# Final normalise-and-add of the expert stage: SBUF layout, residual sum shared between TensorE and VectorE, loads and stores

A Trainium2 kernel in raw Bass, reviewed for correctness before it was run.

## The reference

~~~python
import math
import jax
import jax.numpy as jnp
from jax import lax
import numpy as np
D_MODEL = 1024
BATCH = 1
SEQ = 2048
DEPTH = 1
POOL_WINDOWS = (2, 4, 8, 16)
POOL_GROUPS = 4
POOL_GROUP_DIM = D_MODEL // 8
POOL_WIDTH = POOL_GROUPS * POOL_GROUP_DIM
HEAD_DIM = 64
ATT_PATTERNS = ((128, 1), (512, 4), (2048, 16))
HEADS_PER_GROUP = 4
N_ATT_HEADS = HEADS_PER_GROUP * len(ATT_PATTERNS)
ATT_WIDTH = N_ATT_HEADS * HEAD_DIM
ATT_OUT_WIDTH = HEADS_PER_GROUP * HEAD_DIM
ALIBI_MAX_BIAS = 8.0
ATT_BLOCK = 128
IN_WIDTH = POOL_WIDTH + 3 * ATT_WIDTH + 2 * D_MODEL
N_EXPERT_GROUPS = 4
EXPERTS_PER_GROUP = 8
N_EXPERTS = N_EXPERT_GROUPS * EXPERTS_PER_GROUP
EXPERT_TOPK = 2
D_EXPERT = D_MODEL // 2
MOE_BLOCK = 128
RMS_EPS = 1e-6
kernel_name = 'hybrid_pool_dilated_attn_hmoe_block'
def _rmsnorm(x, g):
    xf = x.astype(jnp.float32)
    y = xf * lax.rsqrt(jnp.mean(xf * xf, axis=-1, keepdims=True) + RMS_EPS)
    return (y * g.astype(jnp.float32)).astype(x.dtype)
def _alibi_slopes():
    h = jnp.arange(1, N_ATT_HEADS + 1, dtype=jnp.float32)
    return jnp.exp2(-ALIBI_MAX_BIAS * h / N_ATT_HEADS)
def _multiscale_pool(u):
    b, s, _ = u.shape
    ug = u.astype(jnp.float32).reshape(b, s, POOL_GROUPS, POOL_GROUP_DIM)
    cs = jnp.cumsum(ug, axis=1)
    t = jnp.arange(s)
    outs = []
    for g, w in enumerate(POOL_WINDOWS):
        csg = cs[:, :, g]
        lagged = jnp.pad(csg[:, : s - w], ((0, 0), (w, 0), (0, 0)))
        count = jnp.minimum(t + 1, w).astype(jnp.float32)[None, :, None]
        outs.append((csg - lagged) / count - ug[:, :, g])
    return jnp.stack(outs, axis=2).astype(u.dtype)
def _dilated_window_attention(q, k, v, window, dilation, slopes):
    b, s, h, hd = q.shape
    sub_len = s // dilation
    nb = -(-sub_len // ATT_BLOCK)
    padded = nb * ATT_BLOCK
    reach = window // dilation
    def to_sub(t):
        t = t.reshape(b, sub_len, dilation, h, hd).transpose(0, 2, 3, 1, 4)
        return jnp.pad(t, ((0, 0), (0, 0), (0, 0), (0, padded - sub_len), (0, 0)))
    def key_blocks(t):
        t = jnp.pad(t, ((0, 0), (0, 0), (0, 0), (ATT_BLOCK, 0), (0, 0)))
        t = t.reshape(b, dilation, h, nb + 1, ATT_BLOCK, hd)
        return jnp.concatenate([t[:, :, :, :-1], t[:, :, :, 1:]], axis=4)
    qb = to_sub(q).reshape(b, dilation, h, nb, ATT_BLOCK, hd)
    kb = key_blocks(to_sub(k))
    vb = key_blocks(to_sub(v))
    scores = jnp.einsum('brhnqd,brhnkd->brhnqk', qb, kb,
                        preferred_element_type=jnp.float32) * (hd ** -0.5)
    qi = jnp.arange(ATT_BLOCK)[:, None]
    ki = jnp.arange(2 * ATT_BLOCK)[None, :]
    delta = ATT_BLOCK + qi - ki
    key_sub = (jnp.arange(nb)[:, None, None] - 1) * ATT_BLOCK + ki[None]
    valid = (delta >= 0) & (delta <= reach) & (key_sub >= 0)
    bias = -slopes[:, None, None] * (delta * dilation).astype(jnp.float32)
    scores = jnp.where(valid[None, None, None], scores + bias[None, None, :, None], -jnp.inf)
    mx = jnp.max(scores, axis=-1, keepdims=True)
    p = jnp.exp(scores - mx)
    den = jnp.sum(p, axis=-1, keepdims=True)
    o = jnp.einsum('brhnqk,brhnkd->brhnqd', p, vb.astype(jnp.float32)) / den
    lse = (mx + jnp.log(den))[..., 0]
    o = o.reshape(b, dilation, h, padded, hd)[:, :, :, :sub_len]
    o = o.transpose(0, 3, 1, 2, 4).reshape(b, s, h, hd)
    lse = lse.reshape(b, dilation, h, padded)[..., :sub_len]
    lse = lse.transpose(0, 3, 1, 2).reshape(b, s, h)
    return o, lse
def _token_mixer(h, w_in, w_pool_group, pool_scale, w_branch_pool, w_branch_att, w_out):
    b, s, _ = h.shape
    proj = h @ w_in
    splits = [POOL_WIDTH, POOL_WIDTH + ATT_WIDTH, POOL_WIDTH + 2 * ATT_WIDTH,
              POOL_WIDTH + 3 * ATT_WIDTH, POOL_WIDTH + 3 * ATT_WIDTH + D_MODEL]
    u, q, k, v, gate_pool, gate_att = jnp.split(proj, splits, axis=-1)
    pooled = _multiscale_pool(u)
    pooled = jnp.einsum('bsgc,gcd->bsgd', pooled, w_pool_group).reshape(b, s, POOL_WIDTH)
    y_pool = (pooled * pool_scale) @ w_branch_pool
    q = q.reshape(b, s, N_ATT_HEADS, HEAD_DIM)
    k = k.reshape(b, s, N_ATT_HEADS, HEAD_DIM)
    v = v.reshape(b, s, N_ATT_HEADS, HEAD_DIM)
    slopes = _alibi_slopes()
    outs, lses = [], []
    for g, (window, dilation) in enumerate(ATT_PATTERNS):
        hs = slice(g * HEADS_PER_GROUP, (g + 1) * HEADS_PER_GROUP)
        o, l = _dilated_window_attention(q[:, :, hs], k[:, :, hs], v[:, :, hs],
                                         window, dilation, slopes[hs])
        outs.append(o)
        lses.append(l)
    weights = jax.nn.softmax(jnp.stack(lses, axis=0), axis=0)
    o = jnp.sum(weights[..., None] * jnp.stack(outs, axis=0), axis=0)
    y_att = o.reshape(b, s, ATT_OUT_WIDTH).astype(h.dtype) @ w_branch_att
    merged = jax.nn.sigmoid(gate_pool) * y_pool + jax.nn.sigmoid(gate_att) * y_att
    return merged @ w_out
def _hier_moe(h, w_group_router, b_group_router, w_expert_router, b_expert_router,
              w_gate, w_up, w_down):
    t_count = h.shape[0]
    hf = h.astype(jnp.float32)
    g_logits = hf @ w_group_router.astype(jnp.float32) + b_group_router.astype(jnp.float32)
    g_prob = jax.nn.softmax(g_logits, axis=-1)
    g_sel = jnp.argmax(g_logits, axis=-1)
    p_group = jnp.take_along_axis(g_prob, g_sel[:, None], axis=1)[:, 0]
    e_logits = (hf @ w_expert_router.astype(jnp.float32)
                + b_expert_router.astype(jnp.float32)).reshape(t_count, N_EXPERT_GROUPS, EXPERTS_PER_GROUP)
    e_logits = jnp.take_along_axis(e_logits, g_sel[:, None, None], axis=1)[:, 0]
    top_v, top_i = lax.top_k(e_logits, EXPERT_TOPK)
    gate_w = p_group[:, None] * jax.nn.softmax(top_v, axis=-1)
    expert_id = g_sel[:, None] * EXPERTS_PER_GROUP + top_i
    n_assign = t_count * EXPERT_TOPK
    e_a = expert_id.reshape(-1).astype(jnp.int32)
    tok_a = jnp.repeat(jnp.arange(t_count, dtype=jnp.int32), EXPERT_TOPK)
    w_a = gate_w.reshape(-1)
    order = jnp.argsort(e_a)
    e_s, tok_s, w_s = e_a[order], tok_a[order], w_a[order]
    counts = jnp.zeros((N_EXPERTS,), jnp.int32).at[e_a].add(1)
    pad_counts = ((counts + MOE_BLOCK - 1) // MOE_BLOCK) * MOE_BLOCK
    pad_end = jnp.cumsum(pad_counts)
    pad_start = pad_end - pad_counts
    raw_start = jnp.cumsum(counts) - counts
    dest = pad_start[e_s] + jnp.arange(n_assign, dtype=jnp.int32) - raw_start[e_s]
    n_blocks = -(-n_assign // MOE_BLOCK) + N_EXPERTS
    n_slots = n_blocks * MOE_BLOCK
    slot_tok = jnp.zeros((n_slots,), jnp.int32).at[dest].set(tok_s)
    slot_w = jnp.zeros((n_slots,), h.dtype).at[dest].set(w_s.astype(h.dtype))
    block_start = jnp.arange(n_blocks, dtype=jnp.int32) * MOE_BLOCK
    block_expert = jnp.minimum(jnp.searchsorted(pad_end, block_start, side='right'),
                               N_EXPERTS - 1).astype(jnp.int32)
    def run_block(args):
        tok, e = args
        xb = h[tok]
        a = xb @ w_gate[e]
        u = xb @ w_up[e]
        return (jax.nn.silu(a) * u) @ w_down[e]
    y = lax.map(run_block, (slot_tok.reshape(n_blocks, MOE_BLOCK), block_expert))
    y = y.reshape(n_slots, D_MODEL) * slot_w[:, None]
    return jnp.zeros((t_count, D_MODEL), h.dtype).at[slot_tok].add(y)
def setup_inputs(seed: int = 0) -> dict:
    key = jax.random.key(seed)
    ks = jax.random.split(key, 24)
    f32 = jnp.float32
    L, D = DEPTH, D_MODEL
    def nrm(k, shape, scale):
        return jax.random.normal(k, shape, f32) * scale
    return {
        'x': nrm(ks[0], (BATCH, SEQ, D), 1.0),
        'c': nrm(ks[1], (BATCH, D), 1.0),
        'w_ada': nrm(ks[2], (L, D, 6 * D), 0.5 * D ** -0.5),
        'b_ada': nrm(ks[3], (L, 6 * D), 0.02),
        'g_pre_mix': 1.0 + nrm(ks[4], (L, D), 0.02),
        'g_post_mix': 1.0 + nrm(ks[5], (L, D), 0.02),
        'g_pre_ffn': 1.0 + nrm(ks[6], (L, D), 0.02),
        'g_post_ffn': 1.0 + nrm(ks[7], (L, D), 0.02),
        'w_in': nrm(ks[8], (L, D, IN_WIDTH), D ** -0.5),
        'w_pool_group': nrm(ks[9], (L, POOL_GROUPS, POOL_GROUP_DIM, POOL_GROUP_DIM), POOL_GROUP_DIM ** -0.5),
        'pool_scale': 1.0 + nrm(ks[10], (L, POOL_WIDTH), 0.02),
        'w_branch_pool': nrm(ks[11], (L, POOL_WIDTH, D), POOL_WIDTH ** -0.5),
        'w_branch_att': nrm(ks[12], (L, ATT_OUT_WIDTH, D), ATT_OUT_WIDTH ** -0.5),
        'w_out': nrm(ks[13], (L, D, D), D ** -0.5),
        'w_group_router': nrm(ks[14], (L, D, N_EXPERT_GROUPS), D ** -0.5),
        'b_group_router': nrm(ks[15], (L, N_EXPERT_GROUPS), 0.01),
        'w_expert_router': nrm(ks[16], (L, D, N_EXPERTS), D ** -0.5),
        'b_expert_router': nrm(ks[17], (L, N_EXPERTS), 0.01),
        'w_exp_gate': nrm(ks[18], (L, N_EXPERTS, D, D_EXPERT), D ** -0.5),
        'w_exp_up': nrm(ks[19], (L, N_EXPERTS, D, D_EXPERT), D ** -0.5),
        'w_exp_down': nrm(ks[20], (L, N_EXPERTS, D_EXPERT, D), D_EXPERT ** -0.5),
    }
def reference(x, c, w_ada, b_ada, g_pre_mix, g_post_mix, g_pre_ffn, g_post_ffn, w_in,
              w_pool_group, pool_scale, w_branch_pool, w_branch_att, w_out,
              w_group_router, b_group_router, w_expert_router, b_expert_router,
              w_exp_gate, w_exp_up, w_exp_down):
    b, s, d = x.shape
    for layer in range(DEPTH):
        mod = jax.nn.silu(c) @ w_ada[layer] + b_ada[layer]
        sh_m, sc_m, gt_m, sh_f, sc_f, gt_f = jnp.split(mod, 6, axis=-1)
        h = _rmsnorm(x, g_pre_mix[layer]) * (1.0 + sc_m[:, None]) + sh_m[:, None]
        y = _token_mixer(h, w_in[layer], w_pool_group[layer], pool_scale[layer],
                         w_branch_pool[layer], w_branch_att[layer], w_out[layer])
        x = x + gt_m[:, None] * _rmsnorm(y, g_post_mix[layer])
        h = _rmsnorm(x, g_pre_ffn[layer]) * (1.0 + sc_f[:, None]) + sh_f[:, None]
        y = _hier_moe(h.reshape(b * s, d), w_group_router[layer], b_group_router[layer],
                      w_expert_router[layer], b_expert_router[layer],
                      w_exp_gate[layer], w_exp_up[layer], w_exp_down[layer]).reshape(b, s, d)
        x = x + gt_f[:, None] * _rmsnorm(y, g_post_ffn[layer])
    return x
_drawn_inputs = setup_inputs
def setup_inputs(seed=0):
    import zlib
    import numpy as np
    out = dict(_drawn_inputs(seed))
    spreads = {}
    factors = {'g_post_ffn': 8.0, 'b_group_router': 4.119, 'b_expert_router': 3.374}
    for name, (base, spread) in spreads.items():
        noise = np.random.default_rng([zlib.crc32(name.encode()), seed]).standard_normal(out[name].shape)
        drawn = base * np.exp(spread * noise) if base else spread * noise
        out[name] = jnp.asarray(drawn.astype(out[name].dtype))
    for name, factor in factors.items():
        out[name] = (out[name] * factor).astype(out[name].dtype)
    return out
~~~

## The kernel before

This version passed the check below.

Parts that the change does not touch are left out, as marked.

~~~python
from contextlib import ExitStack
import concourse.bass as bass
from concourse import mybir
P = 128
D = 1024
SEQ = 2048
KD = D // P
TILES = SEQ // P
TG = SEQ // 512
POOL_WINDOWS = (2, 4, 8, 16)
POOL_TILES = len(POOL_WINDOWS)
HEADS = 12
HPG = 4
DILATIONS = (1, 4, 16)
PAIRS_OF_GROUP = HPG // 2
IN_TILES = (4 * P + 3 * HEADS * 64 + 2 * D) // P
Q_TILE, K_TILE, V_TILE, GATE_TILE = 4, 10, 16, 22
EG, EPG = 4, 8
NE = EG * EPG
DE = 512
KE = DE // P
NB = 64
SUM_TILES = 20
NR = EG + NE
ADA_PAIR, ROW_PAIR, CUT_PAIR, ZERO_PAIR, QK_PAIR = 2, 11, 12, 14, 15
KP_MIX = POOL_TILES + 2
EARLY_K = 5
CUT, CUT_RAW = 512, 4
EPS = 1e-6
# ... lines 30 to 32 left out
ALU = mybir.AluOpType
ACT = mybir.ActivationFunctionType
AX = mybir.AxisListType
# ... lines 36 to 45 left out
class Scope:
# ... lines 47 to 49 left out
    def sb(self, name, shape, dt=F32):
        return self.ctx.enter_context(self.nc.sbuf_tensor(f"{self.name}_{name}", shape, dt))
    def ps(self, name, shape, dt=F32):
        return self.ctx.enter_context(self.nc.psum_tensor(f"{self.name}_{name}", shape, dt))
    def sem(self, name):
        self.sems.append(self.nc.alloc_semaphore(f"{self.name}_{name}"))
# ... lines 56 to 59 left out
def project(nc, x, c, g_pre_mix, ident, w_in, w_ada, h_hi, h_lo, proj, b_ada, gains, mod_dram, y_sum, w_branch_pool, w_branch_att, w_out,
            branch_cut, out_cut, first_qk):
    COLS, RING, XBUF, G = 2 * D, 3, 8, 2
    GROUPS, QUARTERS, WIDE = TILES // G, 4, G * P
    FIRST_GATE = GATE_TILE // 2
    X_FIRST, HALF, FOUR_UNTIL = 3, KD // 2, 24
    assert IN_TILES // 2 - FIRST_GATE == KD
    with ExitStack() as ctx:
# ... lines 68 to 104 left out
        PAIRS = IN_TILES // 2
        LATER = (KP_MIX + KD) * D // CUT
# ... lines 107 to 144 left out
        with nc.Block() as block:
# ... lines 146 to 348 left out
            def _(dve):
# ... lines 350 to 449 left out
                for j in range(first, PAIRS):
# ... lines 451 to 470 left out
                    if j == ROW_PAIR - 1:
                        dve.wait_ge(bias_loaded, 16)
                        for n in range(8):
                            cols = ds(n * 512, 512)
                            dve.wait_ge(row_summed, n + 1)
                            dve.tensor_tensor(mod_row[:, cols], psum[0:1, 0, n % TG, :], mod_row[:, cols], ALU.add).then_inc(row_added, 1)
                        dve.wait_ge(row_added, 8)
def constants(nc, ident):
    with ExitStack() as ctx:
        s = Scope(nc, ctx, "const")
        zeroed, ready = s.sem("zeroed"), s.sem("ready")
        with nc.Block() as block:
            @block.gpsimd
            def _(pool):
                pool.memset(ident[:, :], 0.0).then_inc(zeroed, 1)
                pool.wait_ge(zeroed, 1)
                pool.affine_select(out=ident[:, :], in_=ident[:, :], compare_op=ALU.not_equal, fill=1.0,
                                   base=0, pattern=[[-1, P]], channel_multiplier=1).then_inc(ready, 1)
                pool.wait_ge(ready, 1)
ROW = 66
MASKED = 1e38
def attend(nc, proj, ident, att, branch_cut, w_pool_group, pool_scale, wb_hi, wb_lo, wg, scale, pooled,
# ... lines 493 to 501 left out
    N = len(units)
# ... lines 503 to 507 left out
    RES = 6
    with ExitStack() as ctx:
# ... lines 510 to 534 left out
        def probs_dst(n, a):
            return probT[:, n % 2, a, :]
        def copy_turn(eng, copy, turn, a, dst):
            eng.wait_ge(turned[a], turn + 1)
            copy(dst, p_turn[:, a, :]).then_inc(copied[a], 1)
        def v_dst(q, half, a):
            return v[:, q % 2, ds(8 * half + 4 * a, 4), :].rearrange("p b f -> p (b f)")
        def copy_v(eng, copy, n, a):
            q = pair_of[n]
            if n in v_half_at:
                if q >= 2:
                    eng.wait_ge(weighed, last_of[q - 2] + 1)
                copy_turn(eng, copy, turn_of[n] - 1, a, v_dst(q, v_half_at[n], a))
        def copy_probs(eng, copy, n, a):
            if n >= 2:
                eng.wait_ge(weighed, n - 1)
            copy_turn(eng, copy, turn_of[n], a, probs_dst(n, a))
        with nc.Block() as block:
            @block.sync
            def _(sp):
# ... lines 555 to 565 left out
                sp.dma_start(scale[:, :], pool_scale[0].rearrange("(g p) -> p g", p=P),
                             allow_slow_non_contiguous=True).then_inc(next_loaded, 16)
                sp.dma_start(pooled[:, :, :], proj[0:POOL_TILES * P, 0:512].rearrange("(g p) t -> p g t", p=P)).then_inc(next_loaded, 16)
                sp.dma_start(wr[:, :, 0:EG], w_group_router[0].rearrange("(k p) e -> p k e", p=P)).then_inc(next_loaded, 16)
# ... lines 570 to 585 left out
                for i in range(RES):
                    sp.wait_ge(stored[i], 16 * len(range(i, N, RES)))
                sp.wait_ge(next_loaded, 16 * 7)
                sp.wait_ge(branch_loaded, 16 * 2 * KP_MIX)
# ... lines 590 to 620 left out
            def _(pe):
                def scores(n):
# ... lines 623 to 628 left out
                    for m in range(step):
                        blk = b + m
                        before = max(blk - 1, 0) if width == 2 * P else blk
                        for a in range(2):
# ... lines 633 to 638 left out
                            mm = pe.matmul(p_score[:, n % 2, a, ds(m * width, width)],
                                           qk(q, 0)[part, ds(blk * P, P)],
                                           qk(q, 1)[part, ds(before * P, width)], start=True, stop=True)
                    mm.then_inc(scored, 1)
                def turn(index, tile):
                    for a in range(2):
                        if index:
                            pe.wait_ge(copied[a], index)
                        for m in range(4):
                            tr = pe.transpose(p_turn[:, a, ds(m * P, P)], tile(a, m), ident[:, :])
# ... lines 649 to 657 left out
                def weigh(n):
# ... lines 659 to 665 left out
                    for a in range(2):
                        for m in range(step):
                            for half in range(halves):
                                blk = max(b + m + half + 1 - halves, 0)
                                mm = pe.matmul(p_out[:, n % 2, ds((m * 2 + a) * 64, 64)],
                                               probT[:, n % 2, a, ds((m * halves + half) * P, P)],
                                               v[:, q % 2, blk, ds(64 * a, 64)], start=(half == 0), stop=(half == halves - 1))
                    mm.then_inc(weighed, 1)
                scores(0)
                scores(1)
# ... lines 676 to 749 left out
def merged_tile(z, t):
    return z[:, t // 2 % 2, ds(2 * (t % 2), 2), :].rearrange("p g (k c) -> p (g k) c", c=P)
def out_tile(pe, bank, z_hi, z_lo, t, wo_hi, wo_lo, late_hi, late_lo, k, cols):
    m_hi, m_lo = merged_tile(z_hi, t)[:, k, :], merged_tile(z_lo, t)[:, k, :]
    w_hi, w_lo = (wo_hi[:, k, cols], wo_lo[:, k, cols]) if k < EARLY_K else (late_hi[:, k - EARLY_K, cols], late_lo[:, k - EARLY_K, cols])
# ... lines 755 to 757 left out
def merge(nc, proj, att, ident, w_hi, w_lo, wg, scale, pooled, z_hi, z_lo, out_cut, wo_hi, wo_lo, merged, y):
    CHUNK = 512
    CHUNKS = SEQ // CHUNK
    KP, KA = POOL_TILES, 2
    UNITS = KD * CHUNKS
    DUOS = TILES // 2
    RP, RA, BANKS = 14, 5, 4
    AHEAD = 2
    with ExitStack() as ctx:
# ... lines 767 to 803 left out
        with nc.Block() as block:
            @block.sync
            def _(sp):
# ... lines 807 to 860 left out
                for i in range(RP):
                    sp.wait_ge(m_stored[i], 16 * len(range(i, UNITS, RP)))
                sp.wait_ge(out_loaded, 32 * EARLY_K)
            @block.gpsimd
            def _(pool):
# ... lines 866 to 870 left out
                for k in range(EARLY_K, KD):
                    for i, w in enumerate((w_hi, w_lo)):
                        pool.dma_start(w[:, k - EARLY_K, :], out_cut[i, ds(k * P, P), :]).then_inc(late_loaded[k - EARLY_K], 16)
            @block.tensor
            def _(pe):
                def mix_pooled(c, groups):
                    for g in groups:
# ... lines 878 to 880 left out
                        if n >= 2:
                            pe.wait_ge(z_lo_ready, n - 1)
                        pe.matmul(z_bank(n), wg[:, g, :], pooled[:, g, :], start=True, stop=True).then_inc(z_summed, 1)
                def turn(p):
                    pe.wait_ge(o_ready, p + 1)
# ... lines 886 to 890 left out
                    tr.then_inc(o_turned, 1)
                def branch(n, index, k0, k1, in_hi, in_lo):
                    c, d = divmod(n, KD)
                    if index >= BANKS:
                        pe.wait_ge(y_taken, index - BANKS + 1)
                    cols, bank = ds(d * P, P), y_bank(index)
                    for k in range(k0, k1):
# ... lines 898 to 900 left out
                        mm = pe.matmul(bank, w_lo[:, k, cols], x_hi, start=False, stop=(k == k1 - 1))
                    mm.then_inc(y_summed, 1)
                mix_pooled(0, range(KP))
                for n, phase, d in steps_of_stage():
# ... lines 905 to 920 left out
                for ks in (range(EARLY_K), range(EARLY_K, KD)):
                    for t in range(AHEAD):
                        for half in range(2):
                            cols = ds(half * 512, 512)
                            for k in ks:
                                if k >= EARLY_K:
                                    pe.wait_ge(late_loaded[k - EARLY_K], 32)
                                out_tile(pe, y[:, t, cols], z_hi, z_lo, t, wo_hi, wo_lo, w_hi, w_lo, k, cols)
            @block.scalar
# ... lines 930 to 1036 left out
BATCH = 4
LAST = TILES - 1
def choose(dve, chain, logits, c, first, end):
# ... lines 1040 to 1066 left out
    for t in range(first, end):
        chain.link(dve.tensor_tensor(c["prefix"][:, t + 1, :], c["prefix"][:, t, :], c["both"][:, t, :], ALU.add))
def mix_out(nc, x, merged, pooled, z_hi, z_lo, wo_hi, wo_lo, late_hi, late_lo, y, mod_dram, ident, wr, rbias, x1_dram, h_dram, logits,
            choice):
    with ExitStack() as ctx:
# ... lines 1072 to 1093 left out
        with nc.Block() as block:
# ... lines 1095 to 1116 left out
            def _(act):
                act.wait_ge(eps_ready, 1)
                def split(t):
# ... lines 1120 to 1122 left out
                    nc.scalar.activation(merged_tile(z_hi, t), merged_raw(pooled, t), ACT.Copy).then_inc(m_hi_ready, 1)
                def squares(src, wait, col, squared, rooted, count):
                    act.wait_ge(*wait)
                    if count >= 3:
                        act.wait_ge(recips, max(2 * (count - 2), 3))
                    nc.scalar.activation(sq[:, :], src, ACT.Square, accum_out=ms[:, col:col + 1]).then_inc(squared, 1)
                    act.wait_ge(squared, count)
                    nc.scalar.activation(root[:, col:col + 1], ms[:, col:col + 1], ACT.Sqrt, scale=1.0 / D,
# ... lines 1131 to 1137 left out
                for t in range(1, TILES + 1):
                    if t >= 1:
# ... lines 1140 to 1142 left out
                        squares(x1[:, u % 3, :], (x1_ready, t), 2 + u % 2, x_squared, x_rooted, t)
                        act.dma_start(x1_dram[ds(u * P, P), :], x1[:, u % 3, :]).then_inc(x1_stored[u % 3], 16)
                    if 2 <= t < TILES:
                        squares_y(t)
# ... lines 1147 to 1154 left out
                for i in range(3):
                    act.wait_ge(x1_stored[i], 16 * len(range(i, TILES, 3)))
                for i in range(2):
                    act.wait_ge(h_stored[i], 16 * TILES // 2)
            @block.gpsimd
            def _(pool):
                pool.memset(eps[:, :], EPS).then_inc(eps_ready, 1)
                pool.iota(choice["iota_e"], pattern=[[1, NE]], base=0, channel_multiplier=0,
                          allow_small_or_imprecise_dtypes=True).then_inc(iota_ready, 1)
                def low(t):
                    pool.wait_ge(m_hi_ready, t - 1)
# ... lines 1166 to 1185 left out
            def _(pe):
                def product(t, half):
# ... lines 1188 to 1192 left out
                    for k in range(KD):
                        mm = out_tile(pe, bank, z_hi, z_lo, t, wo_hi, wo_lo, late_hi, late_lo, k, cols)
                    mm.then_inc(y_half, 1)
                def turn(t):
                    pe.wait_ge(h_ready, t + 1)
# ... lines 1198 to 1202 left out
                def route(t):
# ... lines 1204 to 1206 left out
                    for k in range(KD):
                        mm = pe.matmul(p_logit[:, t % 2, 0:NR], hT[:, k, :], wr[:, k, :], start=(k == 0), stop=(k == KD - 1))
                    mm.then_inc(logit_summed, 1)
                pe.sem_inc(y_half, 4)
                product(2, 0)
# ... lines 1212 to 1223 left out
            def _(dve):
                chain = Chain(dve, steps)
                def scale_y(t):
                    dve.wait_ge(y_rooted, t + 1)
                    dve.reciprocal(rstd[:, t % 2:t % 2 + 1], root[:, t % 2:t % 2 + 1]).then_inc(recips, 1)
                    dve.wait_ge(recips, 2 if t == 1 else 2 * t + 1)
                    if t >= 3:
                        dve.wait_ge(x1_stored[t % 3], 16 * (t // 3))
# ... lines 1232 to 1234 left out
                def scale_h(u):
# ... lines 1236 to 1240 left out
                    dve.reciprocal(rstd[:, col:col + 1], root[:, col:col + 1]).then_inc(recips, 1)
                    dve.wait_ge(recips, 2 * u + 2 if u else 3)
                    dve.scalar_tensor_tensor(out=h[:, u % 2, :], in0=x1[:, u % 3, :], scalar=rstd[:, col:col + 1],
                                             in1=mod[:, 2, :], op0=ALU.mult, op1=ALU.mult).then_inc(h_scaled, 1)
# ... lines 1245 to 1275 left out
                take_logits(LAST)
def load_part(eng, g, e, raw_gu, raw_d, w_gate, w_up, w_down, loaded):
    if g < GU:
        half, kp = divmod(g, 4)
# ... lines 1280 to 1286 left out
GU, PARTS = 8, 12
def x1_part(t, raw_gu, raw_d):
    return raw_gu[:, t, :, :, :].rearrange("p m k f -> p (m k f)") if t < GU else raw_d[:, t - GU, :]
def route(nc, logits, choice, ident, table, slot_rows, slot_place, slot_share, raw_gu, raw_d, w_gate, w_up, w_down):
    L, T2 = TILES, 2
    with ExitStack() as ctx:
# ... lines 1293 to 1323 left out
        with nc.Block() as block:
# ... lines 1325 to 1345 left out
            def _(pe):
                pe.wait_ge(picked, 1)
                pe.wait_ge(consts, 1)
                pe.matmul(p_total[:, 0:NE], ones[:, :], prefix[:, L, :], start=True, stop=True).then_inc(ranked, 1)
                pe.matmul(p_rank[:, :], upper[:, :], both.rearrange("p t e -> p (t e)"), start=True, stop=False)
                pe.matmul(p_rank[:, :], ones[:, :], prefix[:, 0:L, :].rearrange("p t e -> p (t e)"), start=False, stop=True
                          ).then_inc(ranked, 1)
                for n in range(T2 * L):
# ... lines 1354 to 1357 left out
                    mm = pe.matmul(p_rows[:, 0:2 * NB], is_low[:, n, :], value[:, n, :], start=(n == 0), stop=(n == T2 * L - 1))
                mm.then_inc(rows_summed, 1)
                pe.wait_ge(entries_ready, 1)
                for r in range(3):
                    mm = pe.matmul(p_table[0:1, ds(r * (NB + 1), NB + 1)], entries[:, r:r + 1], ident[0:NB + 1, 0:NB + 1],
                                   start=True, stop=True)
                mm.then_inc(table_turned, 1)
            @block.sync
            def _(sp):
                for g in range(PARTS):
                    load_part(sp, g, 0, raw_gu, raw_d, w_gate, w_up, w_down, first_loaded)
                sp.wait_ge(first_loaded, 16 * (2 * GU + KE))
            @block.scalar
            def _(act):
# ... lines 1372 to 1382 left out
            def _(dve):
# ... lines 1384 to 1418 left out
                chain.link(dve.tensor_scalar(index[:, :], flat, P - 1, None, ALU.bitwise_and))
                dve.tensor_copy(slot_low[:, :], index[:, :]).then_inc(index_ready, 1)
                dve.wait_ge(index_ready, 2)
                for c in range(T2):
# ... lines 1423 to 1438 left out
                dve.tensor_scalar(slot_rows[:, 0:NB], p_rows[:, 0:NB], -1.0, 0.0, ALU.add, ALU.max).then_inc(rows_ready, 1)
                dve.tensor_copy(slot_share[:, :], p_rows[:, ds(NB, NB)]).then_inc(rows_ready, 1)
                dve.tensor_copy(found[:, :], p_rows[:, 0:NB]).then_inc(rows_ready, 1)
                chain.link(dve.tensor_scalar(place[:, :], p_rows[:, 0:NB], 0.0, dummy[:, 0:1], ALU.is_equal, ALU.mult))
                dve.wait_ge(rows_ready, 3)
                dve.scalar_tensor_tensor(out=slot_place[:, :], in0=place[:, :], scalar=-1.0, in1=found[:, :],
                                         op0=ALU.add, op1=ALU.add).then_inc(rows_ready, 1)
                dve.wait_ge(table_turned, 1)
                chain.link(dve.tensor_copy(table[:, 0:3, :].rearrange("o r b -> o (r b)"), p_table[0:1, 0:3 * (NB + 1)]))
                dve.memset(table[:, 1, 0:1], 0).then_inc(table_ready, 1)
                dve.tensor_copy(table[:, 3, 0:1], now[0:1, NE - 1:NE]).then_inc(table_ready, 1)
                dve.wait_ge(rows_ready, 4)
                dve.wait_ge(table_ready, 2)
def experts(nc, table, slot_rows, slot_place, slot_share, ident, h_dram, raw_gu, raw_d, w_gate, w_up, w_down, y_sum, x1_dram,
            gate_dram, out):
    RING = 8
    with ExitStack() as ctx:
        s = Scope(nc, ctx, "moe")
        hi_gu, lo_gu = s.sb("hi_gu", [P, GU, 2, 2, H2], F32R), s.sb("lo_gu", [P, GU, 2, 2, H2], F32R)
        hi_d, lo_d = s.sb("hi_d", [P, KE, D], F32R), s.sb("lo_d", [P, KE, D], F32R)
        row, place, spare = s.sb("row", [P, 1], I32), s.sb("place", [P, 1], I32), s.sb("spare", [P, 1], I32)
        xg = s.sb("xg", [P, D])
        xT_hi, xT_lo = s.sb("xT_hi", [P, KD, P], F32R), s.sb("xT_lo", [P, KD, P], F32R)
        act_g = s.sb("act_g", [P, 2, H2])
        hid = s.sb("hid", [P, 2, H2])
        hT_hi, hT_lo = s.sb("hT_hi", [P, KE, P], F32R), s.sb("hT_lo", [P, KE, P], F32R)
        ys = s.sb("ys", [P, D])
        y_more = s.sb("y_more", [P, RING - 1, D])
        mod, eps = s.sb("mod", [P, D]), s.sb("eps", [P, 1])
        ms, root, rstd = s.sb("ms", [P, TILES]), s.sb("root", [P, TILES]), s.sb("rstd", [P, TILES])
        p_turn = s.ps("p_turn", [P, 2, 512])
        p_gu = s.ps("p_gu", [P, 2, 2, 512])
        p_y = s.ps("p_y", [P, 2, 512])
        part_loaded = [s.sem(f"part_loaded{g}") for g in range(PARTS)]
        hi_ready = [s.sem(f"hi_ready{g}") for g in range(PARTS)]
        lo_ready = [s.sem(f"lo_ready{g}") for g in range(PARTS)]
        used = [s.sem(f"used{g}") for g in range(PARTS)]
        turned = [s.sem(f"turned{i}") for i in range(2)]
        hi_taken = [s.sem(f"hi_taken{i}") for i in range(2)]
        lo_taken = [s.sem(f"lo_taken{i}") for i in range(2)]
        silu_ready = [s.sem(f"silu_ready{i}") for i in range(2)]
        hid_ready = [s.sem(f"hid_ready{i}") for i in range(2)]
        row_ready, row_seen, gathered, place_ready, first_ready, turn_seen, added, scattered, y_ready, x1_loaded = (s.sem(n) for n in (
            "row_ready", "row_seen", "gathered", "place_ready", "first_ready", "turn_seen", "added", "scattered", "y_ready", "x1_loaded"))
        mod_loaded, eps_ready, warmed, squared, rooted, recips, scaled, summed = (s.sem(n) for n in (
            "mod_loaded", "eps_ready", "warmed", "squared", "rooted", "recips", "scaled", "summed"))
        y_loaded = [s.sem(f"y_loaded{i}") for i in range(RING)]
        y_stored = [s.sem(f"y_stored{i}") for i in range(RING)]
        late_loaded = [s.sem(f"late_loaded{t}") for t in range(PARTS, TILES)]
        def y_tile(t):
            i = t % RING
            return y_more[:, i - 1, :] if i else ys[:, :]
        def y_landed(eng, t):
            eng.wait_ge(y_loaded[t % RING], 16 * (t // RING + 1))
        def entry(eng, r, b, top):
            return eng.value_load(table[0:1, r, ds(b, 1)], min_val=0, max_val=top)
        def by_blocks(eng, body):
            count = entry(eng, 3, 0, NB)
            with eng.Fori(0, NB) as b:
                with eng.If(b < count):
                    body(b)
            return count
        def raw_part(g):
            return raw_gu[:, g, :, :, :] if g < GU else raw_d[:, g - GU, :]
        def hi_part(g):
            return hi_gu[:, g, :, :, :] if g < GU else hi_d[:, g - GU, :]
        def lo_part(g):
            return lo_gu[:, g, :, :, :] if g < GU else lo_d[:, g - GU, :]
        def cut_high(act, g, n, b):
            act.wait_ge(part_loaded[g], (32 if g < GU else 16) * n)
            if b is not None:
                act.wait_ge(used[g], b + 1)
# ... lines 1511 to 1515 left out
            dve.tensor_tensor(lo_part(g), raw_part(g), hi_part(g), ALU.subtract).then_inc(lo_ready[g], 1)
        with nc.Block() as block:
            @block.sync
            def _(sp):
                def load(e, before):
                    for g in range(PARTS):
                        sp.wait_ge(lo_ready[g], before)
                        load_part(sp, g, e, raw_gu, raw_d, w_gate, w_up, w_down, part_loaded[g])
                for g in range(PARTS):
                    sp.sem_inc(part_loaded[g], 32 if g < GU else 16)
                def reload(b):
                    with sp.If(entry(sp, 1, b, 1) > 0):
                        load(entry(sp, 0, b, NE - 1), entry(sp, 2, b, NE))
                sp.dma_start(mod[:, :], gate_dram.partition_broadcast(P)).then_inc(mod_loaded, 16)
                count = by_blocks(sp, reload)
                cut = entry(sp, 2, NB, NE) + 1
                for g in range(PARTS):
                    sp.wait_ge(lo_ready[g], cut)
                    sp.dma_start(x1_part(g, raw_gu, raw_d), x1_dram[ds(g * P, P), :]).then_inc(x1_loaded, 16)
                def load_y(t):
                    sp.dma_start(y_tile(t), y_sum[ds(t * P, P), :]).then_inc(y_loaded[t % RING], 16)
                sp.wait_ge(added, 16 * count + 16)
                for t in range(RING):
                    load_y(t)
                for t in range(TILES):
                    sp.wait_ge(summed, t + 1)
                    sp.dma_start(out[0, ds(t * P, P), :], y_tile(t)).then_inc(y_stored[t % RING], 16)
                    if t < TILES - PARTS:
                        sp.dma_start(x1_part(t, raw_gu, raw_d), x1_dram[ds((PARTS + t) * P, P), :]).then_inc(late_loaded[t], 16)
                    if 1 <= t and t - 1 + RING < TILES:
                        sp.wait_ge(y_stored[(t - 1) % RING], 16 * ((t - 1) // RING + 1))
                        load_y(t - 1 + RING)
                for i in range(RING):
                    sp.wait_ge(y_stored[i], 16 * len(range(i, TILES, RING)))
            @block.gpsimd
            def _(pool):
                def gather(b):
                    pool.wait_ge(turned[1], 2 * b + 3)
                    pool.tensor_copy(row[:, :], slot_rows[:, ds(b, 1)]).then_inc(row_ready, 1)
                    pool.wait_ge(row_ready, b + 1)
                    pool.sem_inc(row_seen, 1)
                    pool.indirect_dma_start(out=xg[:, :], out_offset=None, in_=h_dram,
                                            in_offset=bass.IndirectOffsetOnAxis(ap=row[:, 0:1], axis=0)).then_inc(gathered, 16)
                def add_to_sum(rows):
                    pool.indirect_dma_start(out=y_sum, out_offset=bass.IndirectOffsetOnAxis(ap=rows[:, 0:1], axis=0),
                                            in_=ys[:, :], in_offset=None, compute_op=ALU.add).then_inc(added, 16)
                def scatter(b):
                    pool.wait_ge(added, 16 * b + 16)
                    pool.sem_inc(scattered, 1)
# ... lines 1565 to 1572 left out
                pool.memset(eps[:, :], EPS).then_inc(eps_ready, 1)
                pool.memset(ys[:, :], 0.0).then_inc(first_ready, 1)
                pool.iota(spare[:, :], pattern=[[0, 1]], base=SEQ, channel_multiplier=1).then_inc(first_ready, 1)
                gather(0)
# ... lines 1577 to 1581 left out
            def _(pe):
# ... lines 1583 to 1595 left out
                def block_of(b):
                    n = entry(pe, 2, b, NE) + 1
                    def gate_up(half, kp):
                        g = 4 * half + kp
                        pe.wait_ge(lo_ready[g], n)
                        for k in range(2):
                            for m in range(2):
                                mm = three(p_gu[:, half, m, 0:H2], xT_hi[:, 2 * kp + k, :], xT_lo[:, 2 * kp + k, :],
                                           hi_gu[:, g, m, k, :], lo_gu[:, g, m, k, :], kp + k == 0, kp == 3 and k == 1)
                        mm.then_inc(used[g], 1)
                    def down(k):
                        pe.wait_ge(lo_ready[GU + k], n)
                        for half in range(2):
                            cols = ds(half * 512, 512)
                            mm = three(p_y[:, half, :], hT_hi[:, k, :], hT_lo[:, k, :], hi_d[:, k, cols], lo_d[:, k, cols],
                                       k == 0, k == KE - 1)
                        mm.then_inc(used[GU + k], 1)
                    def turn_h(half):
                        pe.wait_ge(hid_ready[half], b + 2)
# ... lines 1615 to 1625 left out
                    gate_up(1, 2)
                    gate_up(1, 3)
                    turn_x(0, b + 1)
                    pe.wait_ge(lo_taken[0], 2 * b + 3)
                    pe.wait_ge(y_ready, b + 1)
                    down(0)
                    turn_h(1)
                    down(1)
                    turn_x(1, b + 1)
                    pe.wait_ge(lo_taken[1], 2 * b + 3)
                    down(2)
                    down(3)
                for half in range(2):
                    turn_x(half, 0)
                by_blocks(pe, block_of)
            @block.scalar
            def _(act):
                copy = lambda dst, src: nc.scalar.activation(dst, src, ACT.Copy)
                def take_high(half, dst, n_tiles, count):
                    act.wait_ge(turned[half], count + (4 if half else 0))
                    copy(dst, p_turn[:, half, 0:n_tiles * P]).then_inc(hi_taken[half], 1)
                def take_x(half, b):
                    take_high(half, xT_hi[:, ds(4 * half, 4), :].rearrange("p k c -> p (k c)"), 4, 2 * b + 1)
                def block_of(b):
                    new = entry(act, 1, b + 1, 1)
                    n = entry(act, 2, b + 1, NE) + 1
                    def cuts(parts):
                        with act.If(new > 0):
                            for g in parts:
                                cut_high(act, g, n, b)
                    def silu(half):
                        act.wait_ge(used[4 * half + 3], b + 1)
                        nc.scalar.activation(act_g[:, half, :], p_gu[:, half, 0, 0:H2], ACT.Silu).then_inc(silu_ready[half], 1)
                    def take_h(half):
                        take_high(half, hT_hi[:, ds(2 * half, 2), :].rearrange("p k c -> p (k c)"), 2, 2 * b + 2)
# ... lines 1661 to 1668 left out
                    take_x(1, b + 1)
                    cuts(range(4, PARTS))
                    act.wait_ge(used[PARTS - 1], b + 1)
                    act.wait_ge(scattered, b + 1)
                    nc.scalar.activation(ys[:, :], p_y[:, :, :].rearrange("p a c -> p (a c)"), ACT.Copy,
                                         scale=slot_share[:, ds(b, 1)]).then_inc(y_ready, 1)
                for g in range(PARTS):
                    cut_high(act, g, 1, None)
                    if g == 1:
                        take_x(0, 0)
                        take_x(1, 0)
                by_blocks(act, block_of)
                act.wait_ge(eps_ready, 1)
                nc.scalar.activation(root[:, 0:1], eps[:, :], ACT.Sqrt).then_inc(warmed, 1)
                act.wait_ge(warmed, 1)
                for t in range(TILES):
                    y_landed(act, t)
                    if t >= 2:
                        act.wait_ge(squared, t - 1)
                    nc.scalar.activation(p_gu[:, t % 2, :, :].rearrange("p m c -> p (m c)"), y_tile(t), ACT.Square,
                                         accum_out=ms[:, t:t + 1]).then_inc(squared, 1)
                    act.wait_ge(squared, t + 1)
                    nc.scalar.activation(root[:, t:t + 1], ms[:, t:t + 1], ACT.Sqrt, scale=1.0 / D,
                                         bias=eps[:, 0:1]).then_inc(rooted, 1)
            @block.vector
            def _(dve):
                dve.sem_inc(y_ready, 1)
                for u in range(2):
                    dve.sem_inc(hid_ready[u], 1)
                    dve.sem_inc(lo_taken[u], 1)
                def take_low(half, dst, hi, n_tiles, count):
                    dve.wait_ge(hi_taken[half], count)
                    dve.tensor_tensor(dst, p_turn[:, half, 0:n_tiles * P], hi, ALU.subtract).then_inc(lo_taken[half], 1)
                def flat(t, k, n):
                    return t[:, ds(k, n), :].rearrange("p k c -> p (k c)")
                def take_x(half, b):
                    take_low(half, flat(xT_lo, 4 * half, 4), flat(xT_hi, 4 * half, 4), 4, 2 * b + 1)
                def block_of(b):
                    new = entry(dve, 1, b + 1, 1)
                    n = entry(dve, 2, b + 1, NE) + 1
# ... lines 1709 to 1722 left out
                    cuts(range(2, 3))
                    multiply(1)
                    take_x(0, b + 1)
                    take_h(1)
                    cuts(range(3, 4))
                    take_x(1, b + 1)
                    cuts(range(4, PARTS))
                for g in range(PARTS):
                    cut_low(dve, g, 1, None)
                    if g == 1:
                        take_x(0, 0)
                        take_x(1, 0)
                by_blocks(dve, block_of)
                def add(t):
                    dve.wait_ge(scaled, t + 1)
                    if t >= PARTS:
                        dve.wait_ge(late_loaded[t - PARTS], 16)
                    dve.tensor_tensor(y_tile(t), y_tile(t), x1_part(t % PARTS, raw_gu, raw_d), ALU.add).then_inc(summed, 1)
                dve.wait_ge(mod_loaded, 16)
                dve.wait_ge(x1_loaded, 16 * PARTS)
                for t in range(TILES):
                    dve.wait_ge(rooted, t + 1)
                    dve.reciprocal(rstd[:, t:t + 1], root[:, t:t + 1]).then_inc(recips, 1)
                    dve.wait_ge(recips, t + 1)
                    dve.scalar_tensor_tensor(out=y_tile(t), in0=y_tile(t), scalar=rstd[:, t:t + 1],
                                             in1=mod[:, :], op0=ALU.mult, op1=ALU.mult).then_inc(scaled, 1)
                    add(t)
def build(nc, x, c, w_ada, b_ada, g_pre_mix, g_post_mix, g_pre_ffn, g_post_ffn, w_in, w_pool_group, pool_scale,
          w_branch_pool, w_branch_att, w_out, w_group_router, b_group_router, w_expert_router, b_expert_router,
          w_exp_gate, w_exp_up, w_exp_down, out):
    def dram(name, shape, dt=F32):
        return nc.dram_tensor(name, shape, dt).ap()
    mod_dram = dram("modulation", (1, 4 * D))
    proj = dram("projected", (IN_TILES * P, SEQ))
    att = dram("attended", (len(DILATIONS), SEQ, HPG * ROW))
    merged = dram("merged", (D, SEQ))
    x1_dram = dram("x_mixed", (SEQ, D))
    h_dram = dram("h_moe", (SEQ, D))
    y_sum = dram("y_sum", (SUM_TILES * P, D))
    branch_cut = dram("branch_cut", (2, KP_MIX * P, D))
    out_cut = dram("out_cut", (2, D, D))
    with ExitStack() as ctx:
        def top(name, shape, dt=F32, side="left"):
            return ctx.enter_context(nc.sbuf_tensor(name, shape, dt, side=side))
# ... lines 1767 to 1769 left out
        first_qk = ahead.enter_context(nc.sbuf_tensor("first_qk", [P, 2, SEQ], F32, side="right"))
        with ExitStack() as mixer:
            h_hi = mixer.enter_context(nc.sbuf_tensor("h_hi", [P, KD, SEQ], F32R))
            h_lo = mixer.enter_context(nc.sbuf_tensor("h_lo", [P, KD, SEQ], F32R))
# ... lines 1774 to 1778 left out
        with ExitStack() as mixed:
            def mid(name, shape, dt=F32):
                return mixed.enter_context(nc.sbuf_tensor(name, shape, dt))
# ... lines 1782 to 1788 left out
            with ExitStack() as late:
                def right(name, shape):
                    return late.enter_context(nc.sbuf_tensor(name, shape, F32R, side="right"))
                y = late.enter_context(nc.psum_tensor("y", [P, 2, D], F32))
# ... lines 1793 to 1805 left out
_INS = ["x", "c", "w_ada", "b_ada", "g_pre_mix", "g_post_mix", "g_pre_ffn", "g_post_ffn", "w_in", "w_pool_group",
        "pool_scale", "w_branch_pool", "w_branch_att", "w_out", "w_group_router", "b_group_router", "w_expert_router",
        "b_expert_router", "w_exp_gate", "w_exp_up", "w_exp_down"]
def kernel(**inputs):
# ... lines 1810 to 1814 left out
    for name in _INS:
        a = np.ascontiguousarray(inputs[name])
        arrays[f"in_{name}"] = a
        args[name] = nc.dram_tensor(f"in_{name}", a.shape, mybir.dt.from_np(a.dtype), kind="ExternalInput").ap()
    args["out"] = nc.dram_tensor("out_0", (1, SEQ, D), F32, kind="ExternalOutput").ap()
# ... lines 1820 to 1823 left out
~~~

## The change

The tail of the expert stage should stop cycling its sixteen output tiles through an eight-slot ring. The sixteen output tiles of `y_sum` are all loaded at once into `y_all`, which takes over the SBUF of expert weights that are dead by then. The residual add is divided: VectorE keeps nine tiles, and for the other seven TensorE sums `x1` and the scaled `y` in PSUM with identity matmuls, after which ScalarE copies the sum back. The Square scratch moves from PSUM to `hi_gu` so that the PSUM banks are free for these sums.

~~~diff
--- before.py
+++ after.py
@@ -1450,21 +1450,25 @@
                 dve.wait_ge(rows_ready, 4)
                 dve.wait_ge(table_ready, 2)
 def experts(nc, table, slot_rows, slot_place, slot_share, ident, h_dram, raw_gu, raw_d, w_gate, w_up, w_down, y_sum, x1_dram,
             gate_dram, out):
-    RING = 8
+    BY_PE = range(1, TILES - 1, 2)
+    BY_DVE = [t for t in range(TILES) if t not in BY_PE]
     with ExitStack() as ctx:
         s = Scope(nc, ctx, "moe")
-        hi_gu, lo_gu = s.sb("hi_gu", [P, GU, 2, 2, H2], F32R), s.sb("lo_gu", [P, GU, 2, 2, H2], F32R)
-        hi_d, lo_d = s.sb("hi_d", [P, KE, D], F32R), s.sb("lo_d", [P, KE, D], F32R)
+        with ExitStack() as weights:
+            lo_gu, hi_d, lo_d = (weights.enter_context(nc.sbuf_tensor(f"moe_{n}", shape, F32R)) for n, shape in (
+                ("lo_gu", [P, GU, 2, 2, H2]), ("hi_d", [P, KE, D]), ("lo_d", [P, KE, D])))
+        y_all = s.sb("y_all", [P, TILES, D])
+        hi_gu = s.sb("hi_gu", [P, GU, 2, 2, H2], F32R)
         row, place, spare = s.sb("row", [P, 1], I32), s.sb("place", [P, 1], I32), s.sb("spare", [P, 1], I32)
         xg = s.sb("xg", [P, D])
         xT_hi, xT_lo = s.sb("xT_hi", [P, KD, P], F32R), s.sb("xT_lo", [P, KD, P], F32R)
         act_g = s.sb("act_g", [P, 2, H2])
         hid = s.sb("hid", [P, 2, H2])
         hT_hi, hT_lo = s.sb("hT_hi", [P, KE, P], F32R), s.sb("hT_lo", [P, KE, P], F32R)
         ys = s.sb("ys", [P, D])
-        y_more = s.sb("y_more", [P, RING - 1, D])
+        x1_late = s.sb("x1_late", [P, TILES - PARTS, D])
         mod, eps = s.sb("mod", [P, D]), s.sb("eps", [P, 1])
         ms, root, rstd = s.sb("ms", [P, TILES]), s.sb("root", [P, TILES]), s.sb("rstd", [P, TILES])
         p_turn = s.ps("p_turn", [P, 2, 512])
         p_gu = s.ps("p_gu", [P, 2, 2, 512])
@@ -1481,16 +1485,16 @@
         row_ready, row_seen, gathered, place_ready, first_ready, turn_seen, added, scattered, y_ready, x1_loaded = (s.sem(n) for n in (
             "row_ready", "row_seen", "gathered", "place_ready", "first_ready", "turn_seen", "added", "scattered", "y_ready", "x1_loaded"))
         mod_loaded, eps_ready, warmed, squared, rooted, recips, scaled, summed = (s.sem(n) for n in (
             "mod_loaded", "eps_ready", "warmed", "squared", "rooted", "recips", "scaled", "summed"))
-        y_loaded = [s.sem(f"y_loaded{i}") for i in range(RING)]
-        y_stored = [s.sem(f"y_stored{i}") for i in range(RING)]
-        late_loaded = [s.sem(f"late_loaded{t}") for t in range(PARTS, TILES)]
+        y_loaded = [s.sem(f"y_loaded{t}") for t in range(TILES)]
+        y_stored, evicted, pe_added = s.sem("y_stored"), s.sem("evicted"), s.sem("pe_added")
         def y_tile(t):
-            i = t % RING
-            return y_more[:, i - 1, :] if i else ys[:, :]
-        def y_landed(eng, t):
-            eng.wait_ge(y_loaded[t % RING], 16 * (t // RING + 1))
+            return y_all[:, t, :]
+        def x1_tile(t):
+            return x1_part(t, raw_gu, raw_d) if t < PARTS else x1_late[:, t - PARTS, :]
+        def sum_bank(j):
+            return (p_gu[:, 0, :, :], p_gu[:, 1, :, :], p_y[:, :, :])[j % 3]
         def entry(eng, r, b, top):
             return eng.value_load(table[0:1, r, ds(b, 1)], min_val=0, max_val=top)
         def by_blocks(eng, body):
             count = entry(eng, 3, 0, NB)
@@ -1527,27 +1531,24 @@
                     with sp.If(entry(sp, 1, b, 1) > 0):
                         load(entry(sp, 0, b, NE - 1), entry(sp, 2, b, NE))
                 sp.dma_start(mod[:, :], gate_dram.partition_broadcast(P)).then_inc(mod_loaded, 16)
                 count = by_blocks(sp, reload)
+                sp.dma_start(x1_late[:, :, :], x1_dram[PARTS * P:TILES * P, :].rearrange("(t p) d -> p t d", p=P)).then_inc(x1_loaded, 16)
                 cut = entry(sp, 2, NB, NE) + 1
                 for g in range(PARTS):
                     sp.wait_ge(lo_ready[g], cut)
                     sp.dma_start(x1_part(g, raw_gu, raw_d), x1_dram[ds(g * P, P), :]).then_inc(x1_loaded, 16)
-                def load_y(t):
-                    sp.dma_start(y_tile(t), y_sum[ds(t * P, P), :]).then_inc(y_loaded[t % RING], 16)
                 sp.wait_ge(added, 16 * count + 16)
-                for t in range(RING):
-                    load_y(t)
                 for t in range(TILES):
-                    sp.wait_ge(summed, t + 1)
-                    sp.dma_start(out[0, ds(t * P, P), :], y_tile(t)).then_inc(y_stored[t % RING], 16)
-                    if t < TILES - PARTS:
-                        sp.dma_start(x1_part(t, raw_gu, raw_d), x1_dram[ds((PARTS + t) * P, P), :]).then_inc(late_loaded[t], 16)
-                    if 1 <= t and t - 1 + RING < TILES:
-                        sp.wait_ge(y_stored[(t - 1) % RING], 16 * ((t - 1) // RING + 1))
-                        load_y(t - 1 + RING)
-                for i in range(RING):
-                    sp.wait_ge(y_stored[i], 16 * len(range(i, TILES, RING)))
+                    sp.dma_start(y_tile(t), y_sum[ds(t * P, P), :]).then_inc(y_loaded[t], 16)
+                late = [t + 1 if t in BY_PE else t - 1 if t - 1 in BY_PE else t for t in range(TILES)]
+                for t in late:
+                    if t in BY_PE:
+                        sp.wait_ge(evicted, BY_PE.index(t) + 1)
+                    else:
+                        sp.wait_ge(summed, BY_DVE.index(t) + 1)
+                    sp.dma_start(out[0, ds(t * P, P), :], y_tile(t)).then_inc(y_stored, 16)
+                sp.wait_ge(y_stored, 16 * TILES)
             @block.gpsimd
             def _(pool):
                 def gather(b):
                     pool.wait_ge(turned[1], 2 * b + 3)
@@ -1637,8 +1638,28 @@
                     down(3)
                 for half in range(2):
                     turn_x(half, 0)
                 by_blocks(pe, block_of)
+                def x1_in(j):
+                    for half in range(2):
+                        cols = ds(half * 512, 512)
+                        pe.matmul(sum_bank(j)[:, half, :], ident[:, :], x1_tile(BY_PE[j])[:, cols], start=True, stop=False)
+                def y_in(j):
+                    t = BY_PE[j]
+                    pe.wait_ge(scaled, t + 1)
+                    for half in range(2):
+                        cols = ds(half * 512, 512)
+                        mm = pe.matmul(sum_bank(j)[:, half, :], ident[:, :], y_tile(t)[:, cols], start=False, stop=True)
+                    mm.then_inc(pe_added, 1)
+                pe.wait_ge(warmed, 1)
+                pe.wait_ge(x1_loaded, 16 * PARTS + 16)
+                for j in range(len(BY_PE) + 2):
+                    if j < len(BY_PE):
+                        if j >= 3:
+                            pe.wait_ge(evicted, j - 2)
+                        x1_in(j)
+                    if j >= 2:
+                        y_in(j - 2)
             @block.scalar
             def _(act):
                 copy = lambda dst, src: nc.scalar.activation(dst, src, ACT.Copy)
                 def take_high(half, dst, n_tiles, count):
@@ -1680,17 +1701,28 @@
                 by_blocks(act, block_of)
                 act.wait_ge(eps_ready, 1)
                 nc.scalar.activation(root[:, 0:1], eps[:, :], ACT.Sqrt).then_inc(warmed, 1)
                 act.wait_ge(warmed, 1)
-                for t in range(TILES):
-                    y_landed(act, t)
+                def squares(t):
+                    act.wait_ge(y_loaded[t], 16)
                     if t >= 2:
                         act.wait_ge(squared, t - 1)
-                    nc.scalar.activation(p_gu[:, t % 2, :, :].rearrange("p m c -> p (m c)"), y_tile(t), ACT.Square,
+                    nc.scalar.activation(hi_gu[:, t % 2, :, :, :].rearrange("p m k f -> p (m k f)"), y_tile(t), ACT.Square,
                                          accum_out=ms[:, t:t + 1]).then_inc(squared, 1)
                     act.wait_ge(squared, t + 1)
                     nc.scalar.activation(root[:, t:t + 1], ms[:, t:t + 1], ACT.Sqrt, scale=1.0 / D,
                                          bias=eps[:, 0:1]).then_inc(rooted, 1)
+                def evict(t):
+                    j = BY_PE.index(t)
+                    act.wait_ge(pe_added, j + 1)
+                    copy(y_tile(t), sum_bank(j).rearrange("p a c -> p (a c)")).then_inc(evicted, 1)
+                for t in range(TILES):
+                    squares(t)
+                    if t - 4 in BY_PE:
+                        evict(t - 4)
+                for t in range(TILES - 4, TILES):
+                    if t in BY_PE:
+                        evict(t)
             @block.vector
             def _(dve):
                 dve.sem_inc(y_ready, 1)
                 for u in range(2):
@@ -1734,20 +1766,19 @@
                         take_x(1, 0)
                 by_blocks(dve, block_of)
                 def add(t):
                     dve.wait_ge(scaled, t + 1)
-                    if t >= PARTS:
-                        dve.wait_ge(late_loaded[t - PARTS], 16)
-                    dve.tensor_tensor(y_tile(t), y_tile(t), x1_part(t % PARTS, raw_gu, raw_d), ALU.add).then_inc(summed, 1)
+                    dve.tensor_tensor(y_tile(t), y_tile(t), x1_tile(t), ALU.add).then_inc(summed, 1)
                 dve.wait_ge(mod_loaded, 16)
-                dve.wait_ge(x1_loaded, 16 * PARTS)
+                dve.wait_ge(x1_loaded, 16 * PARTS + 16)
                 for t in range(TILES):
                     dve.wait_ge(rooted, t + 1)
                     dve.reciprocal(rstd[:, t:t + 1], root[:, t:t + 1]).then_inc(recips, 1)
                     dve.wait_ge(recips, t + 1)
                     dve.scalar_tensor_tensor(out=y_tile(t), in0=y_tile(t), scalar=rstd[:, t:t + 1],
                                              in1=mod[:, :], op0=ALU.mult, op1=ALU.mult).then_inc(scaled, 1)
-                    add(t)
+                    if t in BY_DVE:
+                        add(t)
 def build(nc, x, c, w_ada, b_ada, g_pre_mix, g_post_mix, g_pre_ffn, g_post_ffn, w_in, w_pool_group, pool_scale,
           w_branch_pool, w_branch_att, w_out, w_group_router, b_group_router, w_expert_router, b_expert_router,
           w_exp_gate, w_exp_up, w_exp_down, out):
     def dram(name, shape, dt=F32):
~~~

## The check

The check is the build for the chip, then a run in the instruction-level simulator with its race detector on. The run must end, and the outputs must be finite and agree with the reference within bounds. The ways it can end:

A. it passes
B. a data race: two accesses to the same memory (SBUF, PSUM or DRAM) that nothing orders, a PSUM bank conflict among them
C. a semaphore race: a wait that different increments can meet, or an increment or clear that is not ordered with a wait and can change what the wait sees
D. deadlock or hang: instructions wait on each other for ever, whether the build finds the cycle, the simulator stops, or the run times out
E. NaN or inf turns up in an output or on the way
F. wrong values: finite, but they differ from the reference by more than the check allows
G. a read of memory that was never written or still holds another tile's data, or an access out of bounds
H. the build refuses the kernel: no space, an operand or instruction that the hardware rules do not allow, or a check of the builder such as low-precision accumulation
I. the chip stops the program with an error

## The review, before the run

**The overlay of `y_all` on dead weights.** `lo_gu` is 8·2·2·256·4 B = 32 KiB per partition, and `hi_d` and `lo_d` are 16 KiB each. `y_all` is 16·1024·4 B = 64 KiB, so after the inner stack closes it covers exactly those three, and `hi_gu` lies behind it.
- TensorE's weight reads end with `down(3)`, which raises `used[PARTS - 1]`. ScalarE waits for that before it writes `ys` and raises `y_ready`. The scatter follows, and SP waits `added, 16 * count + 16` before any `y` load.
- Weight cuts: SP waits `lo_ready[g], cut` for all 12 parts before those loads. `cut_low` comes after `hi_ready`, so ScalarE's writes of `hi_d` are covered too.
- SBUF shrinks: `x1_late` is 16 KiB where `y_more` was 28 KiB.
- A handle is used after its context closes. With the accesses ordered as above, only a builder check on that could object.

**Square scratch in `hi_gu[:, t % 2]`.** TensorE and VectorE have finished with `hi_gu` by the same chain, which reaches ScalarE through `y_loaded[t]`. Slot reuse is covered because `squares(t - 1)` already waited `squared >= t`. The discarded output is F32R, but the sum goes to `ms`, which is F32.

**PSUM banks.** `sum_bank` rotates over `p_gu[:, 0]`, `p_gu[:, 1]` and `p_y`, two banks each, with one 512-column matmul per bank. `x1_in` opens each bank with `start=True` and `y_in` closes it with `start=False`. No other group opens in that bank in between. Reuse waits `evicted, j - 2`, which is the eviction of sum j − 3, the previous holder.
- Last reads of `p_gu`: silu leads to `silu_ready`, the VectorE multiply to `hid_ready`, and TensorE waits for that in `turn_h`.
- Last read of `p_y`: the copy into `ys` raises `y_ready`, but TensorE does not wait for its final value. `x1_in(2)` writes `p_y` before the first `y_in`, so only `pe.wait_ge(warmed, 1)` orders the two.
- `warmed` sits on a later ScalarE instruction. The Trainium skill's PSUM page calls ScalarE's queue strict FIFO and says engine-attached updates fire on completion, so the read is finished. TensorE code here already relies on a last increment covering earlier work. This is the place that deserves the least trust, because it depends on the detector accepting that order for ScalarE.

**Counts.**
- `BY_PE` is 1, 3, …, 13, seven tiles. `BY_DVE` is the even tiles and 15, nine tiles.
- `x1_loaded`: 12 part loads and one late load, 13·16 = 208 = `16 * PARTS + 16`. It is waited for only at its total.
- `y_stored`: 16·16 = 256, also waited for only at its total. Each `y_loaded[t]` has one DMA.
- ScalarE evicts tile 1 at t = 5, 3 at 7, up to 11 at 15, then 13 in the last loop. That makes seven, in the order of `BY_PE.index`.
- The store order `late` is 0, 2, 1, 4, 3, …, 14, 13, 15, a permutation. Its waits on `summed` reach 9 and on `evicted` reach 7.

**Deadlock.** `y_in(k)` needs `evicted >= k` once k ≥ 1, and `scaled >= 2k + 2`. Eviction k comes in ScalarE's order after `squares(2k + 1)`, so the scale it depends on can always run, and it needs only `y_in(k)`. Eviction k − 1 in turn needs only `y_in(k - 1)`. All `y` loads are issued before any store wait, so there is no cycle.

**Reuse of `y_tile(t)`.** The DMA is followed by Square, by the wait on `squared`, by `rooted`, and by VectorE's scale. For odd tiles, `scaled`, the TensorE read, `pe_added`, ScalarE's overwrite, `evicted` and the store follow. VectorE does not touch such a tile after scaling. Even tiles and tile 15 keep the old path through `summed`.

**Shapes and numerics.** `x1_part` gives [128, 1024], and the halves of 512 match the banks. The identity is symmetric and the sum is fp32, so the result is x1 + y. The late rearrange puts row t·128 + p at `[p, t]`, which `x1_tile` reads back. All of `x1_late` and `y_all` is written before it is read.

Chances: A 0.82, B 0.07, C 0.02, D 0.02, E 0.01, F 0.02, G 0.01, H 0.03, I 0.00.

Forecast: A.

## The result

The version passed the check. It also gave the right result on a Trainium2 chip.

## Which parts matter

Each of these was run through the same check:

- the change without its part at lines 1641 to 1641 (from `@block.scalar`) of the kernel before: deadlocked ("DeadlockException: Deadlock detected! / simulate(): machine quiescent with 18 timeline(s) still parked — deadlock: /   core 0 I-10153: parked on SemWait { wait: SyncWait { sync_type: semaphore, id: 172, ant_name: Some("moe_rooted"), wait_mode: sem_ge_imm, wait_value: Some(7), wait_reg: None }, receive_overhead_ns: 7 }")

## Why

The full change passed the build, the simulator with its race detector and the comparison of outputs, and it gave the right result on a chip. One run leaves a part out. The rest below is read from the code.

**The hand-over that the partial run decides.** Without the new TensorE code, nothing raises `pe_added`. ScalarE runs `squares(0)` to `squares(5)`, each raising `rooted` by one. In trip t = 5, `if t - 4 in BY_PE:` holds for tile 1, and `evict(1)` waits on `pe_added, j + 1` with j = 0. `rooted` therefore stands at 6.

In its own code order VectorE finishes trips 0 to 5 and then reaches `dve.wait_ge(rooted, t + 1)` at t = 6, a wait for 7. That is the printed value. VectorE waits for ScalarE, and ScalarE waits for a TensorE instruction that does not exist. The message prints only the VectorE wait; ScalarE's place follows from this count.

**Why the full version does not stop.** `squares` waits for the new TensorE code only through an earlier `evict`. `y_in(0)` is in trip j = 2, ahead of the first `evicted` wait in trip j = 3. That wait is for 1, the eviction of tile 1, which needs only `y_in(0)` from the new TensorE code. SP is the only waiter on `y_stored`, so the store order `late` can delay stores but cannot block another engine.

**PSUM reuse.** Three bank pairs serve seven sums. `x1_in(j)` reuses the pair of `x1_in(j - 3)` after `pe.wait_ge(evicted, j - 2)`, so j = 3 waits for one eviction. A wait for `j - 3` would let `start=True` land on a sum that ScalarE had not yet copied out (not run).

**The first use of `p_y`.** `x1_in(2)` writes it before any `y_in`. The previous reader is ScalarE's scaled copy into `ys`. `pe.wait_ge(warmed, 1)` orders the two, because `warmed` is raised by a later instruction of the same ScalarE queue. `x1_loaded` does not stand in for it: SP's loads wait for `lo_ready`, not for the last `y_ready`. Without the `warmed` wait a race on `p_y` would be the likely result (not run).

**`y_all` over dead weights.** It is 64 KiB per partition, the sum of `lo_gu`, `hi_d` and `lo_d`. All `y` loads come after `lo_ready[g], cut` for the twelve parts, which covers the cuts. They also come after `added, 16 * count + 16`, which covers TensorE's reads: ScalarE waits for `used[PARTS - 1]` before the copy that leads to the scatter. Loads moved above the `added` wait could overwrite weights still in use and could read an unfinished `y_sum` (not run).

**Shared DMA counters.** `x1_loaded` is waited for only at 13·16 = 208 and `y_stored` only at 256, so no wait can be met by a subset of the DMAs. Leaving 192 on `x1_loaded` would let twelve of thirteen loads satisfy it (not run).

**Values.** For the seven tiles 1, 3, …, 13, both halves open with `x1` and close with the scaled `y` through the identity. ScalarE overwrites each such tile only after `pe_added`, and VectorE leaves it alone after `scaled`.

**Not settled.** The addresses of `y_all` were not printed. No run removes the `warmed` wait, the `evicted` wait or the `added` wait one at a time, so their necessity rests on reading.

## On a chip

This version did give the right result on a Trainium2 chip, so the question is closed for that run. The check counts a PSUM bank conflict as a data race, and its detector reported none. The Trainium skill's page "PSUM — Partial Sum Buffer" says that a collision there raises an error and can corrupt data, and here the code's `warmed`, `pe_added` and `evicted` waits keep TensorE and ScalarE apart on the banks of the sums. How many chip runs were made is not shown.

## The review in hindsight

The forecast was right. The deciding step was tracing the first write of `p_y` to "only `pe.wait_ge(warmed, 1)`" and accepting that a later ScalarE increment covers the earlier read, with which the detector's pass is consistent. The finding that an eviction waits for `y_in(k)` agrees with the partial run, whose printed wait is the one that VectorE reaches when ScalarE stops at its first `evict`.

One detail is overstated. The review says that `y_in(k)` needs `evicted >= k` once k ≥ 1. The wait sits under `if j < len(BY_PE)` with j = k + 2, so for k = 5 and 6 there is no new wait, and the last one passed was for 4. This only loosens the dependencies, so the conclusion stands.

## What to carry to other kernels

When work moves to another engine in the middle of a pipeline, count how far each producer gets before its first new wait, and check that the instruction raising that semaphore precedes any wait that depends on it; the partial run stopped at exactly the value such a count gives. When PSUM banks change hands between phases, find the last reader of the old phase and the wait that covers it, bank by bank. When several DMAs in flight together share one semaphore, wait only for the total: the Trainium skill's page "DMA: Bandwidth & Descriptors" says that a lower count does not tell which data has landed.
